# A fourth slot in the ring of split weight tiles, borrowed from the idle half of the dilated-branch operand buffers from the output projection onwards

A Trainium2 kernel in raw Bass, reviewed for correctness before it was run.

## The reference

~~~python
import jax, jax.numpy as jnp
from jax import lax
import numpy as np
import math
D_MODEL = 2048
BATCH = 1
SEQ = 256
DEPTH = 1
ROPE_THETA = 500000.0
NORM_EPS = 1e-6
BLOCK = 128
MAX_POS_OFFSET = 1024
MLA_HEADS = D_MODEL // 128
MLA_NOPE = 128
MLA_ROPE = 64
MLA_V = 128
MLA_QK = MLA_NOPE + MLA_ROPE
MLA_KV_RANK = D_MODEL // 4
MLA_WIDTH = MLA_HEADS * MLA_V
DIL_GROUPS = ((128, 1), (512, 4), (2048, 16))
DIL_N_GROUPS = 3
DIL_HEADS = D_MODEL // 256
DIL_HEAD_DIM = 128
DIL_ROT = DIL_HEAD_DIM // 4
DIL_WIDTH = DIL_HEADS * DIL_HEAD_DIM
DIL_QKV = 3 * DIL_N_GROUPS * DIL_WIDTH
IN_SIZES = (MLA_HEADS * MLA_QK, MLA_KV_RANK + MLA_ROPE, MLA_WIDTH, DIL_QKV, DIL_WIDTH, D_MODEL, D_MODEL)
IN_SPLITS = (3072, 3648, 5696, 14912, 15936, 17984)
IN_TOTAL = 20032
def rms_norm(x, g):
    xf = x.astype(jnp.float32)
    y = xf * lax.rsqrt(jnp.mean(jnp.square(xf), axis=-1, keepdims=True) + NORM_EPS)
    return (y * g.astype(jnp.float32)).astype(x.dtype)
def rotary(x, positions):
    r = x.shape[-1]
    inv_freq = 1.0 / (ROPE_THETA ** (jnp.arange(0, r, 2, dtype=jnp.float32) / r))
    ang = positions.astype(jnp.float32)[:, :, None, None] * inv_freq
    cos, sin = jnp.cos(ang), jnp.sin(ang)
    xf = x.astype(jnp.float32)
    x1, x2 = xf[..., : r // 2], xf[..., r // 2:]
    return jnp.concatenate([x1 * cos - x2 * sin, x2 * cos + x1 * sin], axis=-1).astype(x.dtype)
def partial_rotary(x, positions):
    return jnp.concatenate([rotary(x[..., :DIL_ROT], positions), x[..., DIL_ROT:]], axis=-1)
def causal_dense_attention(q, k, v):
    B, S, H, Dk = q.shape
    n_blk = S // BLOCK
    scale = Dk ** -0.5
    qb = jnp.moveaxis(q.reshape(B, n_blk, BLOCK, H, Dk), 1, 0)
    k_pos = jnp.arange(S)
    def one_block(args):
        q_blk, blk = args
        s = jnp.einsum('bqhd,bkhd->bhqk', q_blk, k, preferred_element_type=jnp.float32) * scale
        q_pos = blk * BLOCK + jnp.arange(BLOCK)
        s = jnp.where(k_pos[None, :] <= q_pos[:, None], s, -jnp.inf)
        p = jax.nn.softmax(s, axis=-1)
        return jnp.einsum('bhqk,bkhd->bqhd', p.astype(v.dtype), v)
    out = lax.map(one_block, (qb, jnp.arange(n_blk)))
    return jnp.moveaxis(out, 0, 1).reshape(B, S, H, v.shape[-1])
def dilated_group_attention(q, k, v, window, dilation):
    B, S, H, D = q.shape
    n_steps = window // dilation
    span = dilation * BLOCK
    s_pad = -(-S // span) * span
    n_blk = s_pad // span
    def to_blocks(t):
        t = jnp.pad(t, ((0, 0), (0, s_pad - S), (0, 0), (0, 0)))
        t = jnp.swapaxes(t.reshape(B, s_pad // dilation, dilation, H, D), 1, 2)
        return t.reshape(B, dilation, n_blk, BLOCK, H, D)
    def with_prev(t):
        prev = jnp.pad(t[:, :, :-1], ((0, 0), (0, 0), (1, 0), (0, 0), (0, 0), (0, 0)))
        return jnp.concatenate([prev, t], axis=3)
    qb = to_blocks(q)
    kb = with_prev(to_blocks(k))
    vb = with_prev(to_blocks(v))
    s = jnp.einsum('brnqhd,brnkhd->brnhqk', qb, kb, preferred_element_type=jnp.float32) * (D ** -0.5)
    q_idx = BLOCK + jnp.arange(BLOCK)[:, None]
    k_idx = jnp.arange(2 * BLOCK)[None, :]
    rel = q_idx - k_idx
    band = (rel >= 0) & (rel <= n_steps)
    has_prev = (jnp.arange(n_blk) > 0)[:, None, None] | (k_idx >= BLOCK)[None]
    valid = band[None] & has_prev
    s = jnp.where(valid[None, None, :, None], s, -jnp.inf)
    m = jnp.max(s, axis=-1, keepdims=True)
    e = jnp.exp(s - m)
    l = jnp.sum(e, axis=-1, keepdims=True)
    o = jnp.einsum('brnhqk,brnkhd->brnqhd', (e / l).astype(v.dtype), vb)
    lse = jnp.swapaxes((m + jnp.log(l))[..., 0], 3, 4)
    def from_blocks(t):
        t = t.reshape((B, dilation, s_pad // dilation) + t.shape[4:])
        t = jnp.swapaxes(t, 1, 2)
        return t.reshape((B, s_pad) + t.shape[3:])[:, :S]
    return from_blocks(o), from_blocks(lse)
def mla_branch(q_all, kv_a, positions, g_kv, w_kv_b):
    B, S, _ = q_all.shape
    q = q_all.reshape(B, S, MLA_HEADS, MLA_QK)
    q = jnp.concatenate([q[..., :MLA_NOPE], rotary(q[..., MLA_NOPE:], positions)], axis=-1)
    c_kv = rms_norm(kv_a[..., :MLA_KV_RANK], g_kv)
    k_pe = rotary(kv_a[..., MLA_KV_RANK:][:, :, None, :], positions)
    kv = jnp.einsum('bsr,rhe->bshe', c_kv, w_kv_b.reshape(MLA_KV_RANK, MLA_HEADS, MLA_NOPE + MLA_V))
    k = jnp.concatenate([kv[..., :MLA_NOPE], jnp.broadcast_to(k_pe, (B, S, MLA_HEADS, MLA_ROPE))], axis=-1)
    v = kv[..., MLA_NOPE:]
    return causal_dense_attention(q, k, v).reshape(B, S, MLA_WIDTH)
def dilated_branch(qkv, positions):
    B, S, _ = qkv.shape
    qkv = qkv.reshape(B, S, 3, DIL_N_GROUPS * DIL_HEADS, DIL_HEAD_DIM)
    q = partial_rotary(qkv[:, :, 0], positions).reshape(B, S, DIL_N_GROUPS, DIL_HEADS, DIL_HEAD_DIM)
    k = partial_rotary(qkv[:, :, 1], positions).reshape(B, S, DIL_N_GROUPS, DIL_HEADS, DIL_HEAD_DIM)
    v = qkv[:, :, 2].reshape(B, S, DIL_N_GROUPS, DIL_HEADS, DIL_HEAD_DIM)
    outs, lses = [], []
    for g, (window, dilation) in enumerate(DIL_GROUPS):
        o, lse = dilated_group_attention(q[:, :, g], k[:, :, g], v[:, :, g], window, dilation)
        outs.append(o)
        lses.append(lse)
    wts = jax.nn.softmax(jnp.stack(lses, axis=0), axis=0)
    o = jnp.sum(wts[..., None] * jnp.stack(outs, axis=0).astype(jnp.float32), axis=0)
    return o.astype(qkv.dtype).reshape(B, S, DIL_WIDTH)
def first_inputs(seed: int = 0) -> dict:
    key = jax.random.key(seed)
    ks = jax.random.split(key, 16)
    def nrm(k, shape, fan_in):
        return jax.random.normal(k, shape, jnp.float32) * (fan_in ** -0.5)
    x = jax.random.normal(ks[0], (BATCH, SEQ, D_MODEL), jnp.float32)
    c = jax.random.normal(ks[1], (BATCH, D_MODEL), jnp.float32)
    offset = jax.random.randint(ks[2], (BATCH, 1), 0, MAX_POS_OFFSET, dtype=jnp.int32)
    positions = jnp.arange(SEQ, dtype=jnp.int32)[None, :] + offset
    w_ada = nrm(ks[3], (DEPTH, D_MODEL, 3 * D_MODEL), D_MODEL)
    b_ada = 0.02 * jax.random.normal(ks[4], (DEPTH, 3 * D_MODEL), jnp.float32)
    g_pre = 1.0 + 0.02 * jax.random.normal(ks[5], (DEPTH, D_MODEL), jnp.float32)
    g_post = 1.0 + 0.02 * jax.random.normal(ks[6], (DEPTH, D_MODEL), jnp.float32)
    w_in = nrm(ks[7], (DEPTH, D_MODEL, IN_TOTAL), D_MODEL)
    g_kv = 1.0 + 0.02 * jax.random.normal(ks[8], (DEPTH, MLA_KV_RANK), jnp.float32)
    w_kv_b = nrm(ks[9], (DEPTH, MLA_KV_RANK, MLA_HEADS * (MLA_NOPE + MLA_V)), MLA_KV_RANK)
    w_mla_proj = nrm(ks[10], (DEPTH, MLA_WIDTH, D_MODEL), MLA_WIDTH)
    w_dil_proj = nrm(ks[11], (DEPTH, DIL_WIDTH, D_MODEL), DIL_WIDTH)
    w_o = nrm(ks[12], (DEPTH, D_MODEL, D_MODEL), D_MODEL)
    return {'x': x, 'c': c, 'positions': positions, 'w_ada': w_ada, 'b_ada': b_ada,
            'g_pre': g_pre, 'g_post': g_post, 'w_in': w_in, 'g_kv': g_kv, 'w_kv_b': w_kv_b,
            'w_mla_proj': w_mla_proj, 'w_dil_proj': w_dil_proj, 'w_o': w_o}
def first_block(x, c, positions, w_ada, b_ada, g_pre, g_post, w_in, g_kv, w_kv_b,
              w_mla_proj, w_dil_proj, w_o):
    for layer in range(DEPTH):
        mod = jnp.einsum('bd,de->be', jax.nn.silu(c), w_ada[layer]) + b_ada[layer]
        shift, scale, gate = jnp.split(mod, 3, axis=-1)
        h = rms_norm(x, g_pre[layer]) * (1.0 + scale[:, None, :]) + shift[:, None, :]
        proj = jnp.einsum('bsd,de->bse', h, w_in[layer])
        q_mla, kv_a, z_mla, qkv_dil, z_dil, gl_mla, gl_dil = jnp.split(proj, IN_SPLITS, axis=-1)
        a = mla_branch(q_mla, kv_a, positions, g_kv[layer], w_kv_b[layer]) * jax.nn.silu(z_mla)
        y_mla = jnp.einsum('bse,ed->bsd', a, w_mla_proj[layer])
        bb = dilated_branch(qkv_dil, positions) * jax.nn.silu(z_dil)
        y_dil = jnp.einsum('bse,ed->bsd', bb, w_dil_proj[layer])
        merged = jax.nn.sigmoid(gl_mla) * y_mla + jax.nn.sigmoid(gl_dil) * y_dil
        out = jnp.einsum('bsd,de->bse', merged, w_o[layer])
        x = x + gate[:, None, :] * rms_norm(out, g_post[layer])
    return x
DEPTH_2 = 2
N_A_LAYERS = DEPTH_2 // 2
N_B_LAYERS = DEPTH_2 - N_A_LAYERS
HEAD_DIM = 128
N_HEADS = D_MODEL // HEAD_DIM
N_KV_A = 4
GROUP_A = N_HEADS // N_KV_A
IDX_HEADS = 16
IDX_DIM = 64
INDEX_TOPK = 256
PLE_DIM = 256
ROPE_THETA_2 = 10000.0
A_BLOCK = 64
B_BLOCK = 128
LN_EPS = 1e-5
DN_ALPHA = (2 * DEPTH_2) ** 0.25
DN_BETA = (8 * DEPTH_2) ** -0.25
ATTN_W = N_HEADS * HEAD_DIM
KV_W_A = N_KV_A * HEAD_DIM
A_SPLITS = (ATTN_W, KV_W_A, KV_W_A, ATTN_W, IDX_HEADS * IDX_DIM, IDX_HEADS, IDX_DIM)
A_IN_WIDTH = sum(A_SPLITS)
NEG_BIG = -1e30
def _split(h, sizes):
    idx, acc = [], 0
    for s in sizes[:-1]:
        acc += s
        idx.append(acc)
    return jnp.split(h, idx, axis=-1)
def _layer_norm(x, g, b):
    xf = x.astype(jnp.float32)
    mu = jnp.mean(xf, axis=-1, keepdims=True)
    var = jnp.mean(jnp.square(xf - mu), axis=-1, keepdims=True)
    y = (xf - mu) * lax.rsqrt(var + LN_EPS) * g.astype(jnp.float32) + b.astype(jnp.float32)
    return y.astype(x.dtype)
def _rope(x, pos):
    half = x.shape[-1] // 2
    inv = ROPE_THETA_2 ** (-jnp.arange(half, dtype=jnp.float32) / half)
    ang = pos.astype(jnp.float32)[..., None] * inv
    cos = jnp.cos(ang)[:, :, None, :]
    sin = jnp.sin(ang)[:, :, None, :]
    xf = x.astype(jnp.float32)
    x1, x2 = xf[..., :half], xf[..., half:]
    return jnp.concatenate([x1 * cos - x2 * sin, x2 * cos + x1 * sin], axis=-1).astype(x.dtype)
def _to_blocks(a, blk):
    b, s = a.shape[0], a.shape[1]
    return a.reshape(b, s // blk, blk, *a.shape[2:]).swapaxes(0, 1)
def _dsa_mixer(x, pos, w_in, w_out):
    B, S, _ = x.shape
    h = x @ w_in
    q, k, v, g, qi, wi, ki = _split(h, A_SPLITS)
    q = _rope(q.reshape(B, S, N_HEADS, HEAD_DIM), pos)
    k = _rope(k.reshape(B, S, N_KV_A, HEAD_DIM), pos)
    v = v.reshape(B, S, N_KV_A, HEAD_DIM)
    qi = _rope(qi.reshape(B, S, IDX_HEADS, IDX_DIM), pos)
    ki = _rope(ki.reshape(B, S, 1, IDX_DIM), pos)[:, :, 0]
    wi = wi.astype(jnp.float32) * (IDX_HEADS ** -0.5 * IDX_DIM ** -0.5)
    k_top = min(INDEX_TOPK, S // 4)
    n_blk = S // A_BLOCK
    key_pos = jnp.arange(S)
    scale = HEAD_DIM ** -0.5
    def block(args):
        i, qb, qib, wib = args
        t = i * A_BLOCK + jnp.arange(A_BLOCK)
        dots = jnp.einsum('bqhd,bsd->bqhs', qib, ki, preferred_element_type=jnp.float32)
        score = jnp.einsum('bqhs,bqh->bqs', jax.nn.relu(dots), wib)
        causal = key_pos[None, :] <= t[:, None]
        score = jnp.where(causal[None], score, NEG_BIG)
        _, sel = lax.top_k(score, k_top)
        valid = sel <= t[None, :, None]
        ks = jax.vmap(lambda kb, ib: kb[ib])(k, sel)
        vs = jax.vmap(lambda vb, ib: vb[ib])(v, sel)
        qg = qb.reshape(B, A_BLOCK, N_KV_A, GROUP_A, HEAD_DIM)
        s = jnp.einsum('bqgrd,bqkgd->bqgrk', qg, ks, preferred_element_type=jnp.float32) * scale
        s = jnp.where(valid[:, :, None, None, :], s, -jnp.inf)
        pr = jax.nn.softmax(s, axis=-1).astype(vs.dtype)
        o = jnp.einsum('bqgrk,bqkgd->bqgrd', pr, vs)
        return o.reshape(B, A_BLOCK, ATTN_W)
    o = lax.map(block, (jnp.arange(n_blk), _to_blocks(q, A_BLOCK),
                        _to_blocks(qi, A_BLOCK), _to_blocks(wi, A_BLOCK)))
    o = o.swapaxes(0, 1).reshape(B, S, ATTN_W)
    return (o * jax.nn.silu(g)) @ w_out
def _stick_breaking_mixer(x, k, v, w_q, w_out):
    B, S, _ = x.shape
    q, g = _split(x @ w_q, (ATTN_W, ATTN_W))
    q = q.reshape(B, S, N_HEADS, HEAD_DIM)
    n_blk = S // B_BLOCK
    key_pos = jnp.arange(S)
    scale = HEAD_DIM ** -0.5
    def block(args):
        i, qb = args
        t = i * B_BLOCK + jnp.arange(B_BLOCK)
        z = jnp.einsum('bqhd,bshd->bhqs', qb, k, preferred_element_type=jnp.float32) * scale
        strict = (key_pos[None, :] < t[:, None])[None, None]
        log_keep = jnp.where(strict, jax.nn.log_sigmoid(-z), 0.0)
        between = lax.cumsum(log_keep, axis=3, reverse=True) - log_keep
        a = jnp.where(strict, jnp.exp(jax.nn.log_sigmoid(z) + between), 0.0)
        o = jnp.einsum('bhqs,bshd->bqhd', a.astype(v.dtype), v)
        return o.reshape(B, B_BLOCK, ATTN_W)
    o = lax.map(block, (jnp.arange(n_blk), _to_blocks(q, B_BLOCK)))
    o = o.swapaxes(0, 1).reshape(B, S, ATTN_W)
    return (o * jax.nn.silu(g)) @ w_out
def second_inputs(seed: int = 0) -> dict:
    key = jax.random.key(seed)
    ks = jax.random.split(key, 14)
    f32 = jnp.float32
    d_in = D_MODEL ** -0.5
    x = jax.random.normal(ks[0], (BATCH, SEQ, D_MODEL), f32)
    p = jax.random.normal(ks[1], (DEPTH_2, BATCH, SEQ, PLE_DIM), f32)
    offs = jax.random.randint(ks[2], (BATCH, 1), 0, 4096, dtype=jnp.int32)
    positions = (offs + jnp.arange(SEQ, dtype=jnp.int32)[None, :]).astype(jnp.int32)
    w_in_a = jax.random.normal(ks[3], (N_A_LAYERS, D_MODEL, A_IN_WIDTH), f32) * d_in
    w_out_a = jax.random.normal(ks[4], (N_A_LAYERS, ATTN_W, D_MODEL), f32) * (ATTN_W ** -0.5 * DN_BETA)
    w_q_b = jax.random.normal(ks[5], (N_B_LAYERS, D_MODEL, 2 * ATTN_W), f32) * d_in
    w_kv_b = jax.random.normal(ks[6], (D_MODEL, 2 * ATTN_W), f32) * d_in
    w_out_b = jax.random.normal(ks[7], (N_B_LAYERS, ATTN_W, D_MODEL), f32) * (ATTN_W ** -0.5 * DN_BETA)
    ln_g = 1.0 + 0.02 * jax.random.normal(ks[8], (DEPTH_2, D_MODEL), f32)
    ln_b = 0.02 * jax.random.normal(ks[9], (DEPTH_2, D_MODEL), f32)
    w_ple = jax.random.normal(ks[10], (DEPTH_2, PLE_DIM, D_MODEL), f32) * PLE_DIM ** -0.5
    w_ple_gate = jax.random.normal(ks[11], (DEPTH_2, D_MODEL, D_MODEL), f32) * d_in
    return {"x": x, "p": p, "positions": positions,
            "w_in_a": w_in_a, "w_out_a": w_out_a,
            "w_q_b": w_q_b, "w_kv_b": w_kv_b, "w_out_b": w_out_b,
            "ln_g": ln_g, "ln_b": ln_b, "w_ple": w_ple, "w_ple_gate": w_ple_gate}
def second_block(x, p, positions, w_in_a, w_out_a, w_q_b, w_kv_b, w_out_b,
              ln_g, ln_b, w_ple, w_ple_gate):
    B, S, _ = x.shape
    k_b = None
    v_b = None
    for i in range(DEPTH_2):
        if i < N_A_LAYERS:
            y = _dsa_mixer(x, positions, w_in_a[i], w_out_a[i])
        else:
            j = i - N_A_LAYERS
            y = _stick_breaking_mixer(x, k_b, v_b, w_q_b[j], w_out_b[j])
        x = _layer_norm(DN_ALPHA * x + y, ln_g[i], ln_b[i])
        x = x + (p[i] @ w_ple[i]) * jax.nn.sigmoid(x @ w_ple_gate[i])
        if i == N_A_LAYERS - 1:
            kb, vb = _split(x @ w_kv_b, (ATTN_W, ATTN_W))
            k_b = kb.reshape(B, S, N_HEADS, HEAD_DIM)
            v_b = vb.reshape(B, S, N_HEADS, HEAD_DIM)
    return x
def setup_inputs(seed=0):
    out = dict(first_inputs(seed))
    for name, value in second_inputs(seed + 1).items():
        if name != "x":
            out[name + "_2"] = value
    return out
def reference(
    x, c, positions, w_ada, b_ada, g_pre, g_post, w_in, g_kv, w_kv_b, w_mla_proj, w_dil_proj,
    w_o, p_2, positions_2, w_in_a_2, w_out_a_2, w_q_b_2, w_kv_b_2, w_out_b_2, ln_g_2, ln_b_2,
    w_ple_2, w_ple_gate_2,
):
    x = first_block(
        x, c, positions, w_ada, b_ada, g_pre, g_post, w_in, g_kv, w_kv_b, w_mla_proj,
        w_dil_proj, w_o,
    )
    return second_block(
        x, p_2, positions_2, w_in_a_2, w_out_a_2, w_q_b_2, w_kv_b_2, w_out_b_2, ln_g_2, ln_b_2,
        w_ple_2, w_ple_gate_2,
    )
_drawn_inputs = setup_inputs
def setup_inputs(seed=0):
    import zlib
    import numpy as np
    out = dict(_drawn_inputs(seed))
    spreads = {}
    factors = {'g_pre': 4.191, 'g_post': 5.315, 'g_kv': 8.0}
    for name, (base, spread) in spreads.items():
        noise = np.random.default_rng([zlib.crc32(name.encode()), seed]).standard_normal(out[name].shape)
        drawn = base * np.exp(spread * noise) if base else spread * noise
        out[name] = __import__('jax').numpy.asarray(drawn.astype(out[name].dtype))
    for name, factor in factors.items():
        out[name] = (out[name] * factor).astype(out[name].dtype)
    return out
~~~

## The kernel before

This version passed the check below.

Parts that the change does not touch are left out, as marked.

~~~python
from contextlib import ExitStack
from collections import deque
import numpy as np
import concourse.bass as bass
from concourse import mybir
F32 = mybir.dt.float32
F32R = mybir.dt.float32r
I32 = mybir.dt.int32
ALU = mybir.AluOpType
ACT = mybir.ActivationFunctionType
AX = mybir.AxisListType.X
T = 256
D = 2048
KT = D // 128
NEG = -1e30
EPS = 1e-6
LN_EPS = 1e-5
ALPHA = 4 ** 0.25
INV_2PI = float(np.float32(1.0 / (2.0 * np.pi)))
MAGIC = 12582912.0
PI_A = 6.28125
PI_B = float(np.float32(np.round((2.0 * np.pi - PI_A) * 2.0 ** 22) / 2.0 ** 22))
PI_C = float(np.float32(2.0 * np.pi - PI_A - PI_B))
NRAW = 5
MORE = 6
NSPL = 3
AHEAD = NSPL - 1
SLACK = 0.2
BACKLOG = 2.0
STEPS = 3
R_MLA = (0, 32)
R_DIL = (32, 16)
R_A = (48, 64)
R_IDX = (112, 32)
NFREQ = 144
def inverse_frequencies():
    f = np.float32
    def first(r):
        e = np.arange(0, r, 2, dtype=f) / f(r)
        return (f(1.0) / np.power(f(500000.0), e)).astype(f)
    def second(half):
        e = -np.arange(half, dtype=f) / f(half)
        return np.power(f(10000.0), e).astype(f)
    return np.concatenate([first(64), first(32), second(64), second(32)])[None, :].astype(f)
def mask_table():
    q = np.arange(T)[:, None]
    k = np.arange(T)[None, :]
    rel = q - k
    causal = rel >= 0
    kinds = [causal, causal & (rel <= 128), causal & (rel % 4 == 0), causal & (rel % 16 == 0), rel > 0]
    m = np.stack([np.where(v, 0.0, NEG).astype(np.float32) for v in kinds], axis=0)
    return np.ascontiguousarray(np.concatenate([m[:, 0:128, 0:128], m[:, 128:, :]], axis=2).transpose(1, 0, 2))
Q0, KV0, ZM0, DQ0, ZD0, GM0, GD0 = 0, 3072, 3648, 5696, 14912, 15936, 17984
GATE0 = 10
STARTED = (2, 0, 3, 1, 4, 5, 6, 7, 8, 9, GATE0)
RESIDENT = (0, 1)
PARTIAL = (9, 2, 3, 4, 5, GATE0, 6, 7, 8)
WHOLE = frozenset([0, 1, *range(12, 22, 2), *range(24, 66, 4)])
GROUPS = ((0, 2), (2, 4), (4, 8), (8, 12))
SOURCES = {"w_in": ("w_in", 0), "w_ada": ("w_ada", 0), "w_kv_b": ("w_kv_b", 0), "w_mla": ("w_mla_proj", 0),
           "w_dil": ("w_dil_proj", 0), "w_o": ("w_o", 0), "w_a": ("w_in_a_2", 0), "w_oa": ("w_out_a_2", 0),
           "w_qb": ("w_q_b_2", 0), "w_kvb": ("w_kv_b_2", None), "w_ob": ("w_out_b_2", 0),
           "w_ple0": ("w_ple_2", 0), "w_ple1": ("w_ple_2", 1), "w_pg0": ("w_ple_gate_2", 0),
           "w_pg1": ("w_ple_gate_2", 1)}
def weight_plan():
    plan = []
    def plan_chunk(w, c0, n, nkt, k0=0):
        for k in range(k0, k0 + nkt, 2):
            plan.append(("w", w, c0, n, k))
    def plan_gemm(seq):
        for w, c0, n, nkt in seq:
# ... lines 72 to 84 left out
    def modulation(j):
        return [("ada", "w_ada", base + 128 * j, 512, k) for k in (0, 8) for base in (2048, 0)]
    plan += modulation(0) + modulation(1)
    for g, (lo, hi) in enumerate(GROUPS):
        nlo, nhi = (GROUPS + ((12, 16),))[g + 1]
        later = sum((modulation(j) for j in range(nlo, nhi)), [])
        slots = [("w", "w_in", opened[n][1], 512, k) for n in STARTED for k in range(lo, hi, 2)]
        for n, slot in enumerate(slots):
            plan.append(slot)
            plan += later[n * len(later) // (len(slots) - 2):(n + 1) * len(later) // (len(slots) - 2)]
    for w, c0, cols, nkt in seq[:3]:
        plan_chunk(w, c0, cols, 4, 12)
# ... lines 97 to 101 left out
    gate_slots = [("gate", "w_ada", 4096 + 512 * c, 512, k) for c in range(4) for k in range(0, KT, 2)]
    for w, c0, nkt in (("w_in", GM0, KT), ("w_in", GD0, KT), ("w_mla", 0, KT), ("w_dil", 0, 8), ("w_o", 0, KT)):
        for c in range(4):
            for k in range(0, nkt, 2):
                plan.append(("w", w, c0 + 512 * c, 512, k))
                if (gate_slots and (c0 == GD0 or (c0 == GM0 and (c == 3 or (c == 2 and k >= 8))) or w == "w_mla")
                        and k % 4 == 2):
                    plan.append(gate_slots.pop(0))
    plan_gemm([("w_a", 5120, 384, KT), ("w_a", 5504, 384, KT), ("w_a", 5888, 336, KT), ("w_a", 2048, 512, KT),
               ("w_a", 2560, 512, KT)])
# ... lines 112 to 129 left out
    plan_gemm(ple_seq(1))
    return plan
def packed_weights(inputs):
    parts = []
    for kind, w, c0, cols, k in weight_plan():
        name, layer = SOURCES[w]
        a = np.asarray(inputs[name])
        a = a if layer is None else a[layer]
        if kind == "ada":
            parts.append(a[k * 128:k * 128 + 1024, c0:c0 + 128].T.reshape(-1))
# ... lines 140 to 142 left out
class Engine:
# ... lines 144 to 153 left out
    def wait(self, *tokens):
        for t in tokens:
            if t is None:
                continue
            if isinstance(t, list):
# ... lines 159 to 175 left out
def due_at(tokens):
    at = 0.0
    for t in tokens:
        if t is not None:
            at = max(at, due_at(t) if isinstance(t, list) else Engine.due.get((t[0].name, t[1]), 0.0))
    return at
AFTER_QUICK = "quick"
# ... lines 183 to 186 left out
def first_and_second_block(nc, i, out):
    ctx = ExitStack()
    with ctx:
        def sem(name):
            return ctx.enter_context(nc.semaphore(name))
        def sb(name, shape, dt=F32, stack=ctx):
            return stack.enter_context(nc.sbuf_tensor(name, shape, dt))
        Engine.due.clear()
        PE = Engine(nc.tensor, sem("s_pe"), lag=0.3)
        AC = Engine(nc.scalar, sem("s_act"), 0.18, 0.85e-3, 0.1)
        VE = Engine(nc.vector, sem("s_dve"), 0.14, 1.05e-3, 0.1)
        GP = Engine(nc.gpsimd, sem("s_pool"), 0.2, 3.4e-3, 0.1)
        SP = Engine(nc.sync, sem("s_sp"))
# ... lines 200 to 205 left out
        G = [Bank(ctx.enter_context(nc.psum_tensor(f"G{n}", [128, 512], F32))) for n in range(4)]
        A = [Bank(ctx.enter_context(nc.psum_tensor(f"A{n}", [128, 512], F32))) for n in range(4)]
        raw = [sb(f"raw{n}", [128, 1024]) for n in range(NRAW)]
        whi = [sb(f"whi{n}", [128, 1024], F32R) for n in range(NSPL)]
        wlo = [sb(f"wlo{n}", [128, 1024], F32R) for n in range(NSPL)]
        raw_sem = [sem(f"raw_sem{n}") for n in range(NRAW + MORE)]
        XH = sb("XH", [128, KT, T], F32R)
        XL = sb("XL", [128, KT, T], F32R)
        FT = sb("FT", [128, KT, T])
        ident = sb("ident", [128, 128])
        ones = sb("ones", [128, 128])
        masks = sb("masks", [128, 4, 384])
        cosT = sb("cosT", [128, 2, NFREQ])
        sinT = sb("sinT", [128, 2, NFREQ])
        small = sb("small", [128, 64])
        nat = [sb(f"nat{n}", [128, 2, 512]) for n in range(2)]
        plan = weight_plan()
        place = [0]
        for kind, w, c0, cols, k in plan:
            place.append(place[-1] + 256 * cols)
        N = len(plan)
        n_open = next(n for n in range(N) if plan[n][4] == 12 and plan[n][0] == "w")
        home, before, uses = [], [], []
        held = {}
        for n in range(N):
            b = n % (NRAW + MORE) if n < n_open else n % NRAW
            home.append(b)
            before.append(held.get(b, (None, 0))[0])
            uses.append(held.get(b, (None, 0))[1] + 1)
            held[b] = (n, uses[n])
        def in_raw(n):
            return raw[home[n]]
        wslots = [n for n in range(N) if plan[n][0] == "w"]
        order = {n: k for k, n in enumerate(wslots)}
        loaded = [None] * N
        raw_free = [None] * N
        split_done = [None] * len(wslots)
        mm_done = [None] * len(wslots)
        state = {"dma": 0, "split": 0, "use": 0}
        def emit_loads():
            while state["dma"] < N:
                n = state["dma"]
                kind, w, c0, cols, k = plan[n]
                if before[n] is not None:
                    if raw_free[before[n]] is None:
                        return
                    SP.wait(raw_free[before[n]])
                done = (raw_sem[home[n]], 16 * uses[n])
                src = i["weights"][place[n]:place[n + 1]].rearrange("(p n) -> p n", p=128)
                nc.sync.dma_start(in_raw(n)[:, 0:2 * cols], src).then_inc(done[0], 16)
                loaded[n] = done
                SP.busy(cols / 340.0)
                Engine.due[(done[0].name, done[1])] = SP.at + 2.0
                state["dma"] += 1
        ada = {}
        def emit_modulation(n):
            kind, w, c0, cols, k = plan[n]
            f = c0 // 128
            r = in_raw(n)[:, :]
            VE.wait(loaded[n], ada["c"][k // 8], ada.get(("t", f)))
            t = VE.mark(nc.vector.tensor_tensor_reduce(
                r, r, ada["cs"][:, 128 * k:128 * k + 1024], 1.0,
                ada["b"][:, f:f + 1] if k == 0 else ada["half"][:, f:f + 1], ALU.mult, ALU.add,
                (ada["half"] if k == 0 else ada["mod"])[:, f:f + 1]))
            ada[("t", f)] = t
            raw_free[n] = [t]
        def emit_gate(n):
            kind, w, c0, cols, k = plan[n]
            VE.wait(loaded[n], ada.get("room"))
            a0 = c0 - 4096
            dst = ada["gate"][:, a0:a0 + 512]
            for kk in range(2):
                r = in_raw(n)[:, 512 * kk:512 * kk + 512]
                cc = csil[:, k + kk:k + kk + 1]
                if k + kk == 0:
                    t = VE.mark(nc.vector.tensor_scalar(dst, r, cc, None, ALU.mult))
                else:
                    VE.wait(ada[("t", c0)])
                    t = VE.mark(nc.vector.scalar_tensor_tensor(out=dst, in0=r, scalar=cc, in1=dst,
                                                               op0=ALU.mult, op1=ALU.add))
                ada[("t", c0)] = t
            raw_free[n] = [t]
            ada["gate_done"] = t
        def emit_splits(upto, most=10 ** 9):
            while state["split"] < min(N, most):
                n = state["split"]
                kind, w, c0, cols, k = plan[n]
                if loaded[n] is None:
                    return
                if kind == "ada":
                    emit_modulation(n)
                elif kind == "gate":
                    if "gate" not in ada:
                        return
                    emit_gate(n)
                else:
                    s = order[n]
                    if s > upto:
                        return
                    if s in WHOLE:
                        state["split"] += 1
                        continue
                    h, l = whi[s % NSPL], wlo[s % NSPL]
                    r = in_raw(n)
                    AC.wait(loaded[n], mm_done[s - NSPL] if s >= NSPL else None)
                    th = AC.mark(nc.scalar.activation(h[:, 0:2 * cols], r[:, 0:2 * cols], ACT.Copy))
                    VE.wait(th)
                    tl = VE.mark(nc.vector.tensor_tensor(l[:, 0:2 * cols], r[:, 0:2 * cols],
                                                         h[:, 0:2 * cols].bitcast(F32), ALU.subtract))
                    split_done[s] = tl
                    raw_free[n] = [tl]
                state["split"] += 1
                emit_loads()
        quick = deque()
        slow = deque()
        wants = {}
        def step(q):
            try:
                wants[id(q[0])] = next(q[0])
            except StopIteration:
                wants.pop(id(q[0]), None)
                q.popleft()
        def may_go(q):
            w = wants.get(id(q[0]))
            if w == AFTER_QUICK:
                return not quick
            return w is None or due_at(w) <= PE.at + SLACK
        def pump(n=1, only=None):
            for _ in range(n):
                q = only if only is not None else (quick or slow)
                if not q:
                    return
                step(q)
        def pump_ready():
            for _ in range(STEPS):
                if max(AC.at, VE.at) > PE.at + BACKLOG:
                    return
                for q in (quick, slow):
                    if q and may_go(q):
                        step(q)
                        break
                else:
                    return
        def drain(*queues):
            for q in queues:
                while q:
                    pump(1, q)
        def drain_all():
            while quick or slow:
                pump()
        gsel = [0]
        def next_pair():
            pair = [G[2 * gsel[0]], G[2 * gsel[0] + 1]]
            gsel[0] ^= 1
            return pair
        x_read = [None] * KT
        def gemm_slot(pair, cols, k0, nkt, xh, xl, ready, start=0, look=0):
            s = state["use"]
            n = wslots[s]
            assert plan[n][3] == cols and plan[n][4] == k0
            emit_splits(s + AHEAD)
            PE.wait(loaded[n] if s in WHOLE else split_done[s])
            for k in range(k0, min(k0 + 2 + look, nkt)):
                while ready[k] is None:
                    pump()
            for kk in range(2):
                k = k0 + kk
                PE.wait(whole_ready[k] if s in WHOLE else ready[k])
                for hf in range(2):
                    o = pair[hf].t[:, 0:cols]
                    if s in WHOLE:
                        ins = nc.tensor.matmul(o, FT[:, k, hf * 128:(hf + 1) * 128],
                                               in_raw(n)[:, kk * cols:(kk + 1) * cols],
                                               start=(k == start), stop=(k == nkt - 1))
                        continue
                    h = xh[:, k, hf * 128:(hf + 1) * 128]
                    l = xl[:, k, hf * 128:(hf + 1) * 128]
                    wh = whi[s % NSPL][:, kk * cols:(kk + 1) * cols]
                    wl = wlo[s % NSPL][:, kk * cols:(kk + 1) * cols]
                    nc.tensor.matmul(o, h, wh, start=(k == start), stop=False)
                    nc.tensor.matmul(o, h, wl, start=False, stop=False)
                    ins = nc.tensor.matmul(o, l, wh, start=False, stop=(k == nkt - 1))
            PE.busy(12 * (cols + 32) / 2400.0)
            t = PE.mark(ins)
            mm_done[s] = t
            if xh is XH:
                x_read[k0] = t
            if s in WHOLE:
                raw_free[n] = [t]
                emit_loads()
            state["use"] += 1
            pump_ready()
            return t
        def gemm(cols, nkt, xh, xl, ready, start=0, look=0, steps=None):
            pair = next_pair()
            PE.wait(pair[0].free, pair[1].free)
            for k0 in range(start, nkt, 2):
                if steps is not None:
                    next(steps, None)
                t = gemm_slot(pair, cols, k0, nkt, xh, xl, ready, start, look)
            return pair, t
        free = {}
        def act_copy(dst, src, waits, func=ACT.Copy, **kw):
            AC.wait(*waits)
            return AC.mark(nc.scalar.activation(dst, src, func, **kw))
        def to_nat(buf, pair, t, cols, key, func=ACT.Copy, acc=None, **kw):
            toks = []
            if acc is not None:
                for hf in range(2):
                    VE.wait(t, free.get(key))
                    toks.append(VE.mark(nc.vector.tensor_tensor(buf[:, hf, 0:cols], pair[hf].t[:, 0:cols],
                                                                acc[:, hf, :], ALU.add)))
                    pair[hf].free = [toks[-1]]
# ... lines 419 to 444 left out
        def transposes(bank, srcs, waits):
            PE.wait(bank.free, *waits)
            for n, a in enumerate(srcs):
                ins = nc.tensor.transpose(bank.t[0:a.shape[1], 128 * n:128 * n + 128], a, ident[:, :])
            PE.busy(0.11 * len(srcs))
            return PE.mark(ins)
        def split_out(dh, dl, src, bank, t, waits):
            th = act_copy(dh, src, [t, *waits])
            VE.wait(th)
            tl = VE.mark(nc.vector.tensor_tensor(dl, src, dh.bitcast(F32), ALU.subtract))
            if bank is not None:
                bank.free = [tl]
            return tl
# ... lines 458 to 461 left out
        p0 = ExitStack()
        kept = sb("kept", [128, len(PARTIAL), 2, 512], F32, p0)
        raw += [sb(f"raw{NRAW + n}", [128, 1024], F32, p0) for n in range(MORE)]
        posi = sb("posi", [128, 4], I32, p0)
        posf = sb("posf", [128, 4], F32, p0)
        part = [kept[:, n] for n in range(len(PARTIAL))]
        sqx = dil[:, 0:4096].rearrange("p (k t) -> p k t", k=KT)
        cs = dil[:, 4096:6144]
# ... lines 470 to 506 left out
        t_ss = PE.mark(ins)
        emit_splits(-1, 4)
        VE.wait(t_ss)
        t = VE.mark(nc.vector.tensor_scalar(rst, G[3].t[:, 0:T], 1.0 / D, EPS, ALU.mult, ALU.add))
        G[3].free = [t]
        t = act_copy(rst, rst, [t], ACT.Sqrt)
        emit_splits(-1, 6)
        VE.wait(t)
        t_r = VE.mark(nc.vector.reciprocal(rst, rst))
# ... lines 516 to 578 left out
        aside = rotary_tables()
        emit_splits(-1)
        operand_rows(*GROUPS[0])
        sums = [(g, n) for g in range(len(GROUPS)) for n in STARTED if n not in RESIDENT]
        pair_of = {gn: A[2 * (x % 2):2 * (x % 2) + 2] for x, gn in enumerate(sums)}
        for g, (lo, hi) in enumerate(GROUPS):
            for n in STARTED:
                if n == STARTED[-1]:
# ... lines 587 to 608 left out
                if g == 2:
                    next(aside, None)
            if g == 1:
                t_csil, d_id, d_mask = later_loads()
# ... lines 613 to 624 left out
        def head_steps(dst, srcs, key, waits, done, banks):
            for n in range(0, len(srcs), 4):
                b = banks[(n // 4) % len(banks)]
                if n:
                    yield b.free
                m = min(4, len(srcs) - n)
                t = transposes(b, srcs[n:n + m], waits)
                src = b.t[:, 0:128 * m]
# ... lines 633 to 660 left out
        def all_scores(scores, waits, release):
            PE.wait(A[0].free, A[1].free, A[3].free, *waits)
            toks = []
            for qb in range(2):
                for h in range(4):
                    bk, o, _ = score_place(qb, h)
                    ps = scores(h, slice(qb * 128, qb * 128 + 128), 128 * (qb + 1))
                    for n, (l, r) in enumerate(ps):
                        ins = nc.tensor.matmul(bk.t[:, o:o + 128 * (qb + 1)], l, r, start=(n == 0),
                                               stop=(n == len(ps) - 1))
                    PE.busy(0.23 * (qb + 1) * len(ps))
                    if (qb, h) in ((0, 3), (1, 1), (1, 3)):
                        toks.append(PE.mark(ins))
# ... lines 674 to 699 left out
        def attention(scores, v, scale, mask, gate, tile0, waits, release, buf):
# ... lines 701 to 703 left out
            yield toks
            for n, (qb, h) in enumerate([(a, b) for a in range(2) for b in range(4)]):
                nk = 128 * (qb + 1)
                bk, o, so = score_place(qb, h)
                VE.wait(toks[0 if qb == 0 else 1 + h // 2], free.get("S"), d_mask, *waits)
                t = VE.mark(nc.vector.tensor_tensor_reduce(S[:, so:so + nk], bk.t[:, o:o + nk], mask(qb, nk),
                                                           1.0, -3e38, ALU.add, ALU.max, st[:, n:n + 1]))
                bk.free = [t]
                if h == 3:
                    m = slice(8 + 4 * qb, 12 + 4 * qb)
                    VE.wait(t)
                    tn = VE.mark(nc.vector.tensor_scalar(st[:, m], st[:, 4 * qb:4 * qb + 4], -scale, None, ALU.mult))
                    AC.wait(tn)
                    for hh in range(4):
                        _, _, so = score_place(qb, hh)
                        x = 4 * qb + hh
                        te = AC.mark(nc.scalar.activation(S[:, so:so + nk], S[:, so:so + nk], ACT.Exp,
                                                          bias=st[:, 8 + x:9 + x], scale=scale,
                                                          accum_out=st[:, 16 + x:17 + x]))
            VE.wait(te)
            tr = VE.mark(nc.vector.reciprocal(st[:, 24:32], st[:, 16:24]))
            yield [te]
            to, t_tr = yield from weighted_values(S, PT, v, te, release)
            on = S[:, 0:1024].rearrange("p (q n) -> p q n", q=2)
            VE.wait(to, tr, t_tr, *waits)
            for qb in range(2):
                for h in range(4):
                    n = 4 * qb + h
                    t = VE.mark(nc.vector.scalar_tensor_tensor(
                        out=on[:, qb, h * 128:(h + 1) * 128], in0=A[qb].t[:, h * 128:(h + 1) * 128],
                        scalar=st[:, 24 + n:25 + n], in1=gate(h, qb), op0=ALU.mult, op1=ALU.mult))
                A[qb].free = [t]
            release.append(t)
            yield [t, *A[2].free, *A[3].free]
            put_heads(on, t, tile0)
        p0.close()
        BH = sb("BH", [128, 8, T], F32R, pd)
        BL = sb("BL", [128, 8, T], F32R, pd)
        dqT = dil[:, 0:3072].rearrange("p (g h t) -> p g h t", g=3, h=4)
        dkT = dil[:, 3072:6144].rearrange("p (g h t) -> p g h t", g=3, h=4)
        dV = dil[:, 6144:9216].rearrange("p (g q n) -> p g q n", g=3, q=2)
        p1 = ExitStack()
        mqT = sb("mqT", [128, 6, T], F32, p1)
        mkT = sb("mkT", [128, 4, T], F32, p1)
        mV = sb("mV", [128, 2, 512], F32, p1)
        mG = [sb(f"mG{n}", [128, 2, 512], F32, p1) for n in range(2)]
        rbuf[0] = [sb(f"ra{n}", [128, 128], F32, p1) for n in range(2)]
        rbuf[1] = [sb(f"rb{n}", [128, 128], F32, p1) for n in range(2)]
        S_ = sb("S_", [128, 1536], F32, p1)
        PT_ = sb("PT_", [128, 1536], F32, p1)
        st_ = sb("st_", [128, 32], F32, p1)
        CH = sb("CH", [128, 4, T], F32R, p1)
        CL = sb("CL", [128, 4, T], F32R, p1)
        kz = sb("kz", [128, 2, T], F32, p1)
        dG = mG[1]
        gk = PT_[:, 0:512]
        nsel = [0]
        nat_free = [None, None]
        nat_busy = [False, False]
        def nat_done(n, tokens):
            nat_free[n] = tokens
            nat_busy[n] = False
        def next_nat():
            nsel[0] = (nsel[0] + 1) % 2
            while nat_busy[nsel[0]]:
                pump()
            nat_busy[nsel[0]] = True
            free["nat"] = nat_free[nsel[0]]
            return nat[nsel[0]], nsel[0]
        def nat_chunk(pair, t, cols, acc=None):
            b, n = next_nat()
            return b, n, to_nat(b, pair, t, cols, "nat", acc=acc)
        def heads4(b, hf):
# ... lines 777 to 802 left out
        def dil_task(u, waits, release):
# ... lines 804 to 807 left out
            for h in range(4):
# ... lines 809 to 865 left out
                dil_left.remove(k)
                bt_tok[k] = [split_out(BH[:, k, :], BL[:, k, :], A[2].t[:, 0:256], A[2], tt_, part_read)]
        def dil_unit(u, rel_prev, start=None):
            release = []
            free["dil"] = list(rel_prev)
            def next_chunk(n):
                if start:
# ... lines 873 to 875 left out
                    return pair, t, None
                if start is not None and n in PARTIAL:
                    return (*gemm(512, KT, XH, XL, ready, start=12), part[PARTIAL.index(n)])
                return (*gemm(512, KT, XH, XL, ready), None)
            for g in range(3):
                for side, nm in enumerate("qk"):
                    key = f"d{nm}{g}"
                    pair, t, acc = next_chunk(3 * g + side)
                    b, n, toks = nat_chunk(pair, t, 512, acc)
                    if acc is not None:
                        part_read.extend(toks)
                    free[key] = list(rel_prev)
                    quick.append(qk_task(b, n, toks, (dqT, dkT)[side][:, g], R_DIL, key))
                pair, t, acc = next_chunk(3 * g + 2)
                ready_tok[f"dV{g}"] = to_nat(dV[:, g], pair, t, 512, "dil", acc=acc)
                if acc is not None:
                    part_read.extend(ready_tok[f"dV{g}"])
                if start is not None and g == 0:
                    latent_chunks()
            pair, t, acc = next_chunk(9)
            free["dG"] = mrel[1] + part_read
            if acc is None:
                ready_tok["dG"] = to_nat(dG, pair, t, 512, "dG", ACT.Silu)
            else:
# ... lines 900 to 997 left out
        def mla_quad(m):
            pair, t = gemm(512, KT, XH, XL, ready, start=0 if m else 12)
            while m in (1, 3) and 2 * m + 1 in dil_left:
                pump()
            free["mG"] = mrel[m % 2] + rel
# ... lines 1003 to 1009 left out
            for p in range(2):
                pair, t = gemm(384, KT, XH, XL, ready)
                b, n, toks = nat_chunk(pair, t, 384)
                if p == 0 and m in (1, 3):
                    drain_all()
                quick.append(mq_task(p, b, n, toks, rp))
# ... lines 1016 to 1031 left out
        GL = [dil[:, 4096 * n:4096 * n + 4096].rearrange("p (q n) -> p q n", q=2) for n in range(2)]
# ... lines 1033 to 1049 left out
        GG = sb("GG", [128, D], F32, px)
# ... lines 1051 to 1075 left out
        def behind(steps, count):
            yield
            for _ in range(count):
                next(steps)
                yield
        def rows_to_x(r, lo=0, hi=KT):
# ... lines 1082 to 1097 left out
        for c in range(4):
            pair, t = gemm(512, KT, XH, XL, ready, steps=steps)
            for hf in range(2):
                dst = GL[0][:, hf, 512 * c:512 * c + 512]
                VE.wait(t, *gl_t[0][c])
                tk = VE.mark(nc.vector.tensor_tensor(dst, pair[hf].t[:, :], dst, ALU.mult))
                pair[hf].free = [tk]
                gl_t[0][c][hf] = tk
        x_used = t
        quick.append(gate_task())
        def x_from_nat(src, c, toks, r):
            for k in range(4 * c, 4 * c + 4, 2):
                b = A[(k // 2) % 4]
                yield [*toks, *b.free]
                t = transposes(b, [src[:, hf, (k + j) * 128:(k + j + 1) * 128] for j in range(2) for hf in range(2)],
                               toks)
                tk = split_out(XH[:, k:k + 2, :], XL[:, k:k + 2, :], b.t[:, :].rearrange("p (k n) -> p k n", k=2),
                               b, t, [x_used])
                r[k] = r[k + 1] = tk
        bready = [bt_tok[k] for k in range(8)]
        nready = [None] * KT
        for c in range(4):
            pair, t = gemm(512, 8, BH, BL, bready)
            toks = []
            for hf in range(2):
                d0 = GL[0][:, hf, 512 * c:512 * c + 512]
                d1 = GL[1][:, hf, 512 * c:512 * c + 512]
                VE.wait(t, *gl_t[1][c])
                tk = VE.mark(nc.vector.tensor_tensor(d1, pair[hf].t[:, :], d1, ALU.mult))
                pair[hf].free = [tk]
                VE.wait(tk, gl_t[0][c][hf])
                toks.append(VE.mark(nc.vector.tensor_tensor(d0, d0, d1, ALU.add)))
            quick.append(x_from_nat(GL[0], c, toks, nready))
        b_used = t
        ready = nready
        OUTn = GL[1]
        ss = small[:, 0:8]
        for c in range(4):
            pair, t = gemm(512, KT, XH, XL, ready)
            for hf in range(2):
                dst = OUTn[:, hf, 512 * c:512 * c + 512]
                ts = act_copy(sq[:, :], pair[hf].t[:, :], [t, free.get("sq")], ACT.Square,
                              accum_out=small[:, 4 * hf + c:4 * hf + c + 1])
                free["sq"] = ts
                VE.wait(ts, *gl_t[1][c], toks[1], rest["GG"])
                tk = VE.mark(nc.vector.tensor_tensor(dst, pair[hf].t[:, :], GG[:, 512 * c:512 * c + 512], ALU.mult))
                pair[hf].free = [tk]
        x_used = t
        VE.wait(ts)
        for hf in range(2):
            t = VE.mark(nc.vector.tensor_reduce(small[:, 8 + hf:9 + hf], small[:, 4 * hf:4 * hf + 4], AX, ALU.add))
        tr_ = rstd(small[:, 18:20], small[:, 8:10], small[:, 20:22], D, EPS, [t])
        drain_all()
        VE.wait(tr_, rest["GG"], d_x2)
        nready = [None] * KT
        def x1_part(c):
            s = slice(512 * c, 512 * c + 512)
            return [VE.mark(nc.vector.scalar_tensor_tensor(
                out=Xn[:, hf, s], in0=OUTn[:, hf, s], scalar=small[:, 18 + hf:19 + hf], in1=Xn[:, hf, s],
                op0=ALU.mult, op1=ALU.add)) for hf in range(2)]
        def new_x(part_of, r):
            toks = part_of(0)
            later = part_of(1)
            yield
            for c in range(4):
                if c in (1, 2):
                    later = part_of(c + 1)
                yield from x_from_nat(Xn, c, toks, r)
                toks = later
        steps = new_x(x1_part, nready)
        next(steps)
        quick.append(steps)
        ready = nready
# ... lines 1171 to 1186 left out
        CP = sb("CP", [128, 3072], F32, p3)
        C2 = CP[:, 0:1536]
        PT2 = CP[:, 1536:3072]
        LB = CP[:, 0:D]
        PL = CP[:, D:3072].rearrange("p (q n) -> p q n", q=2)
# ... lines 1192 to 1195 left out
        LG = GG
# ... lines 1197 to 1208 left out
        def p_task():
            yield [d_pp]
            for layer in range(2):
                t = transposes(A[2], [p_sb[:, 2 * layer + hf, k * 128:(k + 1) * 128]
                                      for k in range(2) for hf in range(2)], [d_pp])
                tk = split_out(BH[:, 2 * layer:2 * layer + 2, :], BL[:, 2 * layer:2 * layer + 2, :],
                               A[2].t[:, :].rearrange("p (k n) -> p k n", k=2), A[2], t, [b_used])
                pready[layer] = [tk, tk]
# ... lines 1217 to 1250 left out
        def topk_task():
            yield AFTER_QUICK
            rfree = [None, None]
            for qb in range(2):
# ... lines 1255 to 1257 left out
                for g in range(0, 16, per):
# ... lines 1259 to 1267 left out
                    R = S2[:, 512 * m:512 * m + 512]
# ... lines 1269 to 1343 left out
        def layer_norm(layer, ready, steps):
            nonlocal x_used, ln_loaded
            st = small[:, 0:48].rearrange("p (h c s) -> p h c s", h=2, c=4)
            for c in range(4):
                if c == 0:
                    last_steps = rest_of_rows(steps)
                    pairs = [next_pair(), next_pair()]
                    for pair in pairs:
                        PE.wait(pair[0].free, pair[1].free)
                        for k0 in range(0, 12, 2):
                            if pair is pairs[0] and k0 < 8:
                                next(steps)
                            gemm_slot(pair, 512, k0, KT, XH, XL, ready)
                    for _ in last_steps:
# ... lines 1358 to 1397 left out
            def norm_part(c):
                s = slice(512 * c, 512 * c + 512)
                toks = [None, None]
                for hf in (1, 0):
                    d = Xn[:, hf, s]
                    if c and hf:
                        t = act_copy(d, d, [t_st], ACT.Identity, bias=small[:, 58 + hf:59 + hf],
                                     scale=small[:, 56 + hf:57 + hf])
# ... lines 1406 to 1414 left out
                ln_tok[c] = toks
                if c == 3 and layer == 0:
                    GP.wait(*toks)
                    ln_loaded[:] = [load(GP, "lg1", LG[:, :], i["ln_g_2"][1:2, :].to_broadcast([128, D]))]
                return toks
            steps = new_x(norm_part, r)
            next(steps)
            quick.append(steps)
            return r
        ln_tok = [None] * 4
        def ple(layer, ready, last):
            nonlocal x_used
            outs = []
            for c in range(4):
                pair, t = gemm(512, 2, BH[:, 2 * layer:2 * layer + 2, :], BL[:, 2 * layer:2 * layer + 2, :],
                               pready[layer])
                b = PL
                free["pl"] = [free.get("PT"), free.get("pl_used")]
                toks = to_nat(b, pair, t, 512, "pl")
                trail = None
                if not last and c == 3:
                    drain_all()
                    r = [None] * KT
# ... lines 1438 to 1451 left out
                if last:
# ... lines 1453 to 1456 left out
                    outs.append((s, 16))
                elif c < 3:
                    quick.append(x_rows(c, tx))
            x_used = t
# ... lines 1461 to 1463 left out
            def rest_of():
                for _ in range(2):
                    yield next(steps)
                yield from x_rows(3, tx)
                yield from steps
# ... lines 1469 to 1480 left out
        def stick(c, tg, rel):
# ... lines 1482 to 1487 left out
            tz = []
            for m, (bk, so, nh, nk, m0) in enumerate(((A[0], 0, 4, 128, 0), (A[1], 512, 2, 256, 128),
                                                      (A[3], 1024, 2, 256, 128))):
                VE.wait(toks[m], free.get("S"), d_strict)
# ... lines 1492 to 1562 left out
        SP.wait(*outs)
        assert state["use"] == len(wslots) and state["dma"] == N
        p3.close()
        px.close()
        pd.close()
_INS = ["x", "c", "positions", "b_ada", "g_post", "g_kv", "p_2", "positions_2", "ln_g_2", "ln_b_2"]
def kernel(**inputs):
# ... lines 1570 to 1582 left out
    for name, a in given.items():
        arrays[f"in_{name}"] = a
        aps[name] = nc.dram_tensor(f"in_{name}", a.shape, mybir.dt.from_np(a.dtype), kind="ExternalInput").ap()
    out = nc.dram_tensor("out_0", (1, T, D), F32, kind="ExternalOutput").ap()
# ... lines 1587 to 1590 left out
~~~

## The change

The weight stream rounds raw fp32 tiles into a high and a low fp32r part, kept in a ring of three buffer pairs that the matmuls consume. After the dilated projection the upper halves of `BH` and `BL` have no further use, so they become a fourth pair, and the splits may then run three slots ahead of TensorE instead of two. `split_home` names the buffer pair of each slot, `split_before` names the slot that held it last, and `spare_free` carries the token that opens the borrowed pair. The aim is to hide more of the ScalarE and VectorE split time behind the matmuls without allocating SBUF.

~~~diff
--- before.py
+++ after.py
@@ -23,9 +23,9 @@
 PI_C = float(np.float32(2.0 * np.pi - PI_A - PI_B))
 NRAW = 5
 MORE = 6
 NSPL = 3
-AHEAD = NSPL - 1
+MORE_SPL = 1
 SLACK = 0.2
 BACKLOG = 2.0
 STEPS = 3
 R_MLA = (0, 32)
@@ -240,8 +240,17 @@
         loaded = [None] * N
         raw_free = [None] * N
         split_done = [None] * len(wslots)
         mm_done = [None] * len(wslots)
+        s_late = next(s for s, n in enumerate(wslots) if plan[n][1] == "w_o") + 2
+        split_home, split_before = [], []
+        for s in range(len(wslots)):
+            ring = NSPL if s < s_late else NSPL + MORE_SPL
+            split_home.append(s % ring)
+            held = [p for p in range(s) if split_home[p] == split_home[s]] if s < s_late + 2 * ring else [s - ring]
+            split_before.append(held[-1] if held else None)
+        def ahead(s):
+            return NSPL - 1 if s < s_late - 2 else NSPL + MORE_SPL - 1
         state = {"dma": 0, "split": 0, "use": 0}
         def emit_loads():
             while state["dma"] < N:
                 n = state["dma"]
@@ -285,8 +294,9 @@
                                                                op0=ALU.mult, op1=ALU.add))
                 ada[("t", c0)] = t
             raw_free[n] = [t]
             ada["gate_done"] = t
+        spare_free = []
         def emit_splits(upto, most=10 ** 9):
             while state["split"] < min(N, most):
                 n = state["split"]
                 kind, w, c0, cols, k = plan[n]
@@ -304,11 +314,20 @@
                         return
                     if s in WHOLE:
                         state["split"] += 1
                         continue
-                    h, l = whi[s % NSPL], wlo[s % NSPL]
+                    prior = split_before[s]
+                    if prior is None and s >= s_late:
+                        released = spare_free[0]
+                    elif prior is not None:
+                        released = mm_done[prior]
+                        if released is None:
+                            return
+                    else:
+                        released = None
+                    h, l = whi[split_home[s]], wlo[split_home[s]]
                     r = in_raw(n)
-                    AC.wait(loaded[n], mm_done[s - NSPL] if s >= NSPL else None)
+                    AC.wait(loaded[n], released)
                     th = AC.mark(nc.scalar.activation(h[:, 0:2 * cols], r[:, 0:2 * cols], ACT.Copy))
                     VE.wait(th)
                     tl = VE.mark(nc.vector.tensor_tensor(l[:, 0:2 * cols], r[:, 0:2 * cols],
                                                          h[:, 0:2 * cols].bitcast(F32), ALU.subtract))
@@ -362,9 +381,9 @@
         def gemm_slot(pair, cols, k0, nkt, xh, xl, ready, start=0, look=0):
             s = state["use"]
             n = wslots[s]
             assert plan[n][3] == cols and plan[n][4] == k0
-            emit_splits(s + AHEAD)
+            emit_splits(s + ahead(s))
             PE.wait(loaded[n] if s in WHOLE else split_done[s])
             for k in range(k0, min(k0 + 2 + look, nkt)):
                 while ready[k] is None:
                     pump()
@@ -379,10 +398,10 @@
                                                start=(k == start), stop=(k == nkt - 1))
                         continue
                     h = xh[:, k, hf * 128:(hf + 1) * 128]
                     l = xl[:, k, hf * 128:(hf + 1) * 128]
-                    wh = whi[s % NSPL][:, kk * cols:(kk + 1) * cols]
-                    wl = wlo[s % NSPL][:, kk * cols:(kk + 1) * cols]
+                    wh = whi[split_home[s]][:, kk * cols:(kk + 1) * cols]
+                    wl = wlo[split_home[s]][:, kk * cols:(kk + 1) * cols]
                     nc.tensor.matmul(o, h, wh, start=(k == start), stop=False)
                     nc.tensor.matmul(o, h, wl, start=False, stop=False)
                     ins = nc.tensor.matmul(o, l, wh, start=False, stop=(k == nkt - 1))
             PE.busy(12 * (cols + 32) / 2400.0)
@@ -738,8 +757,11 @@
             put_heads(on, t, tile0)
         p0.close()
         BH = sb("BH", [128, 8, T], F32R, pd)
         BL = sb("BL", [128, 8, T], F32R, pd)
+        for n in range(MORE_SPL):
+            for ring, spare in ((whi, BH), (wlo, BL)):
+                ring.append(spare[:, 4 + 4 * n:8 + 4 * n, :].rearrange("p k t -> p (k t)"))
         dqT = dil[:, 0:3072].rearrange("p (g h t) -> p g h t", g=3, h=4)
         dkT = dil[:, 3072:6144].rearrange("p (g h t) -> p g h t", g=3, h=4)
         dV = dil[:, 6144:9216].rearrange("p (g q n) -> p g q n", g=3, q=2)
         p1 = ExitStack()
@@ -1128,8 +1150,9 @@
                 VE.wait(tk, gl_t[0][c][hf])
                 toks.append(VE.mark(nc.vector.tensor_tensor(d0, d0, d1, ALU.add)))
             quick.append(x_from_nat(GL[0], c, toks, nready))
         b_used = t
+        spare_free.append(t)
         ready = nready
         OUTn = GL[1]
         ss = small[:, 0:8]
         for c in range(4):
~~~

## The check

The check is the build for the chip, then a run in the instruction-level simulator with its race detector on. The run must end, and the outputs must be finite and agree with the reference within bounds. The ways it can end:

A. it passes
B. a data race: two accesses to the same memory (SBUF, PSUM or DRAM) that nothing orders, a PSUM bank conflict among them
C. a semaphore race: a wait that different increments can meet, or an increment or clear that is not ordered with a wait and can change what the wait sees
D. deadlock or hang: instructions wait on each other for ever, whether the build finds the cycle, the simulator stops, or the run times out
E. NaN or inf turns up in an output or on the way
F. wrong values: finite, but they differ from the reference by more than the check allows
G. a read of memory that was never written or still holds another tile's data, or an access out of bounds
H. the build refuses the kernel: no space, an operand or instruction that the hardware rules do not allow, or a check of the builder such as low-precision accumulation
I. the chip stops the program with an error

## The review, before the run

**Borrowed memory.** `spare[:, 4 + 4 * n:8 + 4 * n, :]` with n = 0 is k-tiles 4 to 7, which is 4 x 256 = 1024 contiguous fp32r elements per partition. That is the shape of `whi0`, and the dtype is already F32R. `MORE_SPL = 1`, so the slice stays inside the eight tiles. The largest access is `2 * cols` = 1024.

The earlier readers are the `w_dil` matmuls through `gemm(512, 8, BH, BL, bready)`. The first split into the spare waits on `spare_free[0]`, the token of the last of those matmuls. ScalarE waits for it directly. VectorE writes `wlo[3]` only after `VE.wait(th)`, so it inherits the order, as the other ring entries always did.

The later users of `BH` and `BL` that are visible are `p_task` and `ple`. Both index `2 * layer:2 * layer + 2`, which is tiles 0 to 3 and disjoint from 4 to 7. `pd`, which owns both tensors, closes last.

**Is `spare_free` filled in time?** Let W be the first `w_o` slot and L = `s_late` = W + 2. A use s < L-2 looks ahead by 2, so it reaches at most L-1, which is still on the ring of three. Use W is the first to reach L and L+1. `spare_free.append(t)` stands before the `w_o` loop, so index 0 exists.

**The change from three to four.** Slots L-3 to L-1 cover homes 0, 1 and 2. Slots L to L+3 cover 0, 1, 2 and 3. For s < L + 8 the list `held` scans all earlier slots, so `held[-1]` is the true last holder. From L + 8 on, `[s - ring]` is s-4, which has the same home. From L on, only the first slot with home 3 has no holder, and it takes the spare token.

With W = 400, L = 402 would have home 2, whose last holder is 401. Its token does not exist at uses 400 and 401, so `if released is None: return` postpones the split. At use 402 `mm_done[401]` is set and the split is emitted. The cost is a bubble, not a wrong order.

**Can a use miss its split?** At use s every `mm_done` below s is set, and the holder of any slot up to s is below s. The new early return therefore cannot stop the split of s itself. A missing `split_done[s]` would be skipped silently by `PE.wait`, so this was the dangerous case, and it is closed. Raw loads still advance after each split.

In steady state a lookahead of 3 on a ring of 4 needs holder s+3-4 = s-1, already issued. Before L the lookahead of 2 on a ring of 3 also needs s-1.

**WHOLE slots.** They occupy a home number but no buffer. Their `mm_done` is later than any real holder's on the in-order PE stream, so waiting on it is conservative. All of them lie in the opening.

**Deadlock.** Every wait names a token already emitted. Gate slots cannot be stuck behind a postponed split: 32 are needed and 38 positions exist before `w_dil`.

**Semaphores.** No new semaphore or increment is added. The raw-buffer counts `16 * uses[n]` are untouched.

**Names and build.** `held` is reused only after its dictionary is finished, and `ring` is rebound only after its last integer use. `AHEAD` is replaced at its visible use. No SBUF is added. Reader and writer both index by `split_home[s]`.

**Numerics.** The products and the accumulation order are unchanged.

**Least trust.** The deeper lookahead shifts the model times `AC.at`, `VE.at` and `PE.at`, so `pump_ready` may interleave background tasks differently. A task that relied on its place in the emission order rather than on a token would now show. The visible tasks carry tokens, for example `[x_used]` in `x_from_nat` and `[b_used]` in `p_task`. An alias of `BH` tiles 4 to 7 in the parts left out is the other residual risk.

Chances: A 0.90, B 0.04, C 0.005, D 0.015, E 0.005, F 0.015, G 0.005, H 0.01, I 0.005.

Forecast: A

## The result

The version passed the check. It also gave the right result on a Trainium2 chip.

## An earlier try

An earlier version of this change failed with a data race:

~~~text
RaceCondition: Single-core race (core 0)
WRITE(whi2) without proper synchronization with prior op WRITE(whi2) which is Activation instruction #676, but this WRITE is only synchronized with Activation instructions through #671.
Prior Instruction I-10676 : ACT Activation wait:S[s_pe]>=549 out=[dt.float32r@whi2_set:[[1024, 128], [1, 1024]]] in=[dt.float32@raw2_set:[[1024, 128], [1, 1024]], 0, 1, 0] func=ActivationFunctionType.Copy  update:S[s_act]++1
Current Instruction I-10702 : ACT Activation wait:S[raw_sem3]>=1376 out=[dt.float32r@whi2_set:[[1024, 128], [1, 1024]]] in=[dt.float32@raw3_set:[[1024, 128], [1, 1024]], 0, 1, 0] func=ActivationFunctionType.Copy  update:S[s_act]++1
~~~

From that version to this one:

~~~diff
--- before.py
+++ after.py
@@ -309,22 +309,30 @@
                         return
                     emit_gate(n)
                 else:
                     s = order[n]
                     if s > upto:
                         return
                     if s in WHOLE:
                         state["split"] += 1
                         continue
+                    prior = split_before[s]
+                    if prior is None and s >= s_late:
+                        released = spare_free[0]
+                    elif prior is not None:
+                        released = mm_done[prior]
+                        if released is None:
+                            return
+                    else:
+                        released = None
                     h, l = whi[split_home[s]], wlo[split_home[s]]
                     r = in_raw(n)
-                    AC.wait(loaded[n], spare_free if split_before[s] is None and s >= s_late else
-                            mm_done[split_before[s]] if split_before[s] is not None else None)
+                    AC.wait(loaded[n], released)
                     th = AC.mark(nc.scalar.activation(h[:, 0:2 * cols], r[:, 0:2 * cols], ACT.Copy))
                     VE.wait(th)
                     tl = VE.mark(nc.vector.tensor_tensor(l[:, 0:2 * cols], r[:, 0:2 * cols],
                                                          h[:, 0:2 * cols].bitcast(F32), ALU.subtract))
                     split_done[s] = tl
                     raw_free[n] = [tl]
                 state["split"] += 1
                 emit_loads()
         quick = deque()
~~~

## Why

**The join of the two rings.** Call `s_late` L. The line `split_home.append(s % ring)` moves from modulus 3 to modulus 4 at L, so L can land on the pair held by L-1. `mm_done[s]` is set at the end of `gemm_slot`, after `emit_splits` has run for that use. From use L-2, `ahead` returns 3, so L is already within reach while `mm_done[L-1]` is still None.

The earlier try passed `mm_done[split_before[s]]` straight to `AC.wait`, and the loop there does `if t is None: continue`. The dependence vanished without an error. The tool reported `WRITE(whi2)` after a prior `WRITE(whi2)`, and the later instruction waits on `raw_sem3`.

The place can be deduced. The two writes take raw buffers 2 and 3. Raw homes follow `n % NRAW` by then, and no gate slots remain near `w_o`. So the loads are one apart, or a larger number that is 1 modulo 5. Around the join, holders lie one to six slots back. Distance six would be L+3 after L-3, which use L reaches only when that token exists. That leaves L after L-1, both on pair 2, so L is 6 modulo 12.

A missing wait there exposes more than the two writes. The matmuls of L-1 are emitted later and would have read a pair already given to L. The wrong sums that could follow were not run.

**What the fix does.** `if released is None: return` leaves `state["split"]` at L. With the home deduced above, uses L-2 and L-1 both return. Use L finds `mm_done[L-1]` and emits L with that wait. It can then emit L+1 on the borrowed pair, L+2 after L-3, and L+3 after L-2. From use L+1 onwards, slot s+3 needs s-1, whose token exists.

**The return cannot starve a use.** `PE.wait` would also skip a None `split_done[s]`. At use s every `mm_done` below s is set, and the holder of slot s is below s, so this return never keeps slot s from being split before its own matmuls. A return that could fire for the slot being used would have let TensorE read an unsplit pair.

**The borrowed pair.** `spare[:, 4 + 4 * n:8 + 4 * n, :]` with n = 0 is 4 x 256 = 1024 elements, the size of `whi0`. Its previous readers are the `w_dil` matmuls, and `spare_free.append(t)` stores the token of the last slot. The Trainium skill, "TensorE: Matmul & The Clock Gate", says matmuls start and complete in program order, so that token covers the earlier reads. VectorE's write to the low half follows through `VE.wait(th)`.

The `+ 2` in `s_late` makes use W, the first `w_o` slot, the first to reach L, and the append precedes it. Without the `+ 2`, and with W at 1, 2 or 3 modulo 4, uses inside `w_dil` could reach the borrowed pair while `spare_free[0]` does not exist. The remainder deduced above puts W at 4 modulo 12, where the first slot on that pair would be W+3 and use W the first to reach it. That was not run.

**Later users of BH and BL.** `p_task` and `ple` index `2 * layer:2 * layer + 2`, tiles 0 to 3 only. For users in the lines left out, the passing run with the race detector on is the evidence.

**Not settled.** No time is given, so whether the fourth pair hides split time, and what the pause at L costs, is open. The number L itself is not printed; only its remainder is inferred.

## On a chip

The version also gave the right result on a Trainium2 chip, so correctness on hardware does not rest on the simulator alone. The speed gain that the deeper lookahead aims at is left open: nothing shown measures it.

## The review in hindsight

The review was right, and it worked out the step that decided the case: "Its token does not exist at uses 400 and 401, so `if released is None: return` postpones the split." Its sample value, L = 402 with home 2 and last holder 401, agrees with the remainder that the earlier try's message implies, and it names the line whose absence made that try race.

The second deciding step was the check that the early return cannot skip the split of the slot in use. Its remark that a None `split_done[s]` "would be skipped silently by `PE.wait`" is the same mechanism that dropped the wait in the earlier try.

Its order of trust was reasonable. It put least trust in the interleaving by `pump_ready` and in possible aliases of `BH`. The change of ring size was the fragile place, as the earlier try shows. The review had closed that place with numbers, so the forecast did not suffer.

## What to carry to other kernels

When a ring changes size while in use, list the holder of every slot around the change and the use at which its release token comes into being. A fixed distance such as s minus ring size is not valid across the join: the new slot may share a buffer with the slot just before it. Where the wait helper skips None, a token that does not exist yet is a dropped dependence and not an error, so the wait must not be emitted before its token exists; where the emitter stops and retries, as here, the retry must be shown to succeed before the slot is used.
